# A change to a kernel

A Trainium2 kernel in raw Bass. Each change is traced through the code before it is run; then its result is given, and at the end why.

## The inputs

From the reference program:

~~~python
D_MODEL = 1024
BATCH = 1
SEQ = 256
DEPTH = 1
CHUNK = 64
EPS = 1e-6
ATTN_HEAD_DIM = 64
ATTN_WIDTH = D_MODEL // 2
ATTN_HEADS = ATTN_WIDTH // ATTN_HEAD_DIM
LEFT_CHUNKS = 8
BAND = (LEFT_CHUNKS + 1) * CHUNK
REL_CLIP = 128
N_REL = 2 * REL_CLIP + 1
DN_HEAD_DIM = 128
DN_WIDTH = D_MODEL - ATTN_WIDTH
DN_HEADS = DN_WIDTH // DN_HEAD_DIM
CONV_WIDTH = 4
MIX_WIDTH = ATTN_WIDTH + DN_WIDTH
IN_PROJ_WIDTH = 3 * ATTN_WIDTH + 4 * DN_WIDTH + 2 * DN_HEADS
PEER_HEADS = 8
PEER_KEY_DIM = 256
PEER_HALF = PEER_KEY_DIM // 2
N_KEYS = 128
N_EXPERTS = N_KEYS * N_KEYS
PEER_TOPK = 16
PEER_BLOCK = 128
HG_HEADS = 8
HG_DK = 128
HG_DV = 128
HG_KEY_WIDTH = HG_HEADS * HG_DK
HG_WIDTH = HG_HEADS * HG_DV
SB_HEADS = 16
SB_DH = 64
SB_WIDTH = SB_HEADS * SB_DH
SB_BLOCK = 128
FF_HIDDEN = (8 * D_MODEL + 3 * 256 - 1) // (3 * 256) * 256
IN_SPLITS = (HG_KEY_WIDTH, HG_KEY_WIDTH, HG_WIDTH, HG_WIDTH, SB_WIDTH, SB_WIDTH, SB_WIDTH, D_MODEL, D_MODEL)
IN_WIDTH = sum(IN_SPLITS)
def setup_inputs(seed=0):
    out = dict(first_inputs(seed))
    for name, value in second_inputs(seed + 1).items():
        if name != "x":
            out[name + "_2"] = value
    return out
def setup_inputs(seed=0):
    import zlib
    import numpy as np
    out = dict(_drawn_inputs(seed))
    spreads = {}
    factors = {'norm1_gain': 5.356,
     'attn_q_gain': 8.0,
     'attn_k_gain': 8.0,
     'attn_out_gain': 23.629,
     'dn_a_log': 3.118,
     'dn_out_gain': 7.685,
     'norm2_gain': 10.959,
     'peer_query_gain': 13.057,
     'norm1_gain_2': 3.928,
     'hg_out_norm_2': 107.8,
     'sb_q_norm_2': 40.235,
     'sb_k_norm_2': 36.854,
     'norm2_gain_2': 14.806}
    for name, (base, spread) in spreads.items():
        noise = np.random.default_rng([zlib.crc32(name.encode()), seed]).standard_normal(out[name].shape)
        drawn = base * np.exp(spread * noise) if base else spread * noise
        out[name] = jnp.asarray(drawn.astype(out[name].dtype))
    for name, factor in factors.items():
        out[name] = (out[name] * factor).astype(out[name].dtype)
    return out
~~~

## The kernel

This version passes the check below. Parts that the changes do not touch are left out, as marked.

~~~python
from contextlib import ExitStack
import concourse.bass as bass
from concourse import mybir
F32 = mybir.dt.float32
F32R = mybir.dt.float32r
U32 = mybir.dt.uint32
ALU = mybir.AluOpType
ACT = mybir.ActivationFunctionType
AX = mybir.AxisListType.X
P = 128
D = 1024
KT = D // P
S = 256
# ... lines 14 to 21 left out
O_CONST = 0
# ... lines 23 to 33 left out
class Stream:
# ... lines 35 to 37 left out
    def add(self, count, source, cols, turned=False):
# ... lines 39 to 52 left out
    def load(self, sp, n, rounds, j, seg):
        start, _, source, cols, _, _, _ = seg
# ... lines 55 to 60 left out
    def issue(self, sp, upto):
        for seg in self.segments:
            start, count = seg[0], seg[1]
            lo, hi = max(self.issued, start), min(upto, start + count)
# ... lines 65 to 79 left out
class Steps:
    def __init__(self, eng, sem, done=0):
        self.eng, self.sem, self.done = eng, sem, done
    def __call__(self, ins):
        self.done += 1
        ins.then_inc(self.sem, 1)
        self.eng.wait_ge(self.sem, self.done)
# ... lines 87 to 92 left out
        _, k, tokens = key
        return self.piece(k)[:, k if k < 2 else (k + 2) % 4, tokens]
def build(nc, A, out):
    with ExitStack() as ctx:
# ... lines 97 to 100 left out
        psf = ps[:, :, :].rearrange("p b n -> p (b n)")
# ... lines 102 to 109 left out
        def sem(name):
            stage_sems.append(nc.alloc_semaphore(name))
            return stage_sems[-1]
# ... lines 113 to 116 left out
        def at(off, *shape):
            n = 1
            for s in shape:
                n *= s
            v = lead[:, off:off + n] if off < O_R else mem[:, off - O_R:off - O_R + n]
            if len(shape) == 2:
                v = v.rearrange("p (a b) -> p a b", b=shape[1])
            elif len(shape) == 3:
                v = v.rearrange("p (a b c) -> p a b c", b=shape[1], c=shape[2])
            return v
        def wide(ap, n):
            return ap.unsqueeze(2).to_broadcast([ap.shape[0], ap.shape[1], n])
        ident = at(O_CONST, P)
        ones = at(O_CONST + 128, P)
        anti = at(O_CONST + 256, P)
        upper = at(O_CONST + 384, P)
# ... lines 133 to 269 left out
        def transposes(pe, pairs):
            for o, i in pairs:
                last = pe.transpose(o, i, ident[0:i.shape[0], 0:i.shape[0]])
            return last
        def turn_rows(pe, rows, s_t, b0=0):
            for q in range(4):
                transposes(pe, [(psf[:, b0 * 512 + (k * TT + tt) * P:b0 * 512 + (k * TT + tt + 1) * P],
                                 rows[:, tt, k * P:(k + 1) * P])
# ... lines 278 to 282 left out
        def turned_lo(dve, s_hi, s_lo, b0=0, o_hi=O_X_HI, o_lo=O_X_LO):
            for q in range(4):
                dve.wait_ge(s_hi, b0 + q + 1)
                hi, lo = (atr(o, KT * S)[:, q * 512:(q + 1) * 512] for o in (o_hi, o_lo))
                dve.tensor_tensor(lo, ps[:, b0 + q, :], hi.bitcast(F32), ALU.subtract).then_inc(s_lo, 1)
        x = at(O_R, TT, D)
        O_MODS = O_R + TT * D
        O_S = O_MODS + 6 * D
# ... lines 291 to 294 left out
        O_P1 = O_S + 3 * D
        N_P1 = 3 * 512 + 512
        p1 = at(O_P1, TT, N_P1)
        O_BA = O_P1 + TT * N_P1
        ba = at(O_BA, TT, 8)
        w_ba = at(O_BA + 16, KT, 8)
        O_CV = O_BA + 96
# ... lines 302 to 304 left out
        conv = at(O_S, 12, S)
# ... lines 306 to 316 left out
        gate_row = at(O_P1 + N_P1 + 512, 512)
        gate_bias = at(O_P1 + N_P1, 512)
# ... lines 319 to 353 left out
        def load_gate(eng, row):
            eng.wait_ge(s_grow, 16)
            eng.dma_start(row, gate_rows.to_broadcast([P, D])).then_inc(s_grow, 16)
        def norm_roots(act, rows, src, s_sq, s_src=None):
            for tt in range(TT):
                if s_src is not None:
                    act.wait_ge(s_src, tt + 1)
                act.activation(rows[:, tt, :], src[:, tt, :], ACT.Square, accum_out=tiny[:, tt:tt + 1]).then_inc(s_sq, 1)
# ... lines 362 to 365 left out
        class Norm:
            def __init__(self, tag, rows, src, scale, shift=None, full=None, bank0=4):
                self.bank0 = bank0
                self.rows, self.src, self.scale, self.shift, self.full = rows, src, scale, shift, full
                (self.s_inv, self.s_h, self.s_t, self.s_full, self.s_hi, self.s_lo) = (sem(f"{tag}_{n}") for n in (
                    "inverse", "rows", "transposed", "full", "hi", "lo"))
            def inverse(self, dve):
                dve.reciprocal(tiny[:, 4:6], tiny[:, 2:4]).then_inc(self.s_inv, 1)
                dve.wait_ge(self.s_inv, 1)
                dve.tensor_scalar(self.rows[:, 0, :], self.src[:, 0, :], tiny[:, 4:5], None, ALU.mult).then_inc(self.s_h, 1)
            def other_row(self, act):
                act.wait_ge(self.s_inv, 1)
                act.activation(self.rows[:, 1, :], self.src[:, 1, :], ACT.Identity, scale=tiny[:, 5:6]).then_inc(self.s_h, 1)
            def turn(self, pe):
                pe.wait_ge(self.s_h, TT)
                turn_rows(pe, self.rows, self.s_t, self.bank0)
# ... lines 382 to 388 left out
            def lo(self, dve, q):
# ... lines 390 to 406 left out
        class FirstNorm(Norm):
            def __init__(self, tag, rows, src, scale, shift, full, turned, first):
                super().__init__(tag, rows, src, scale, shift, full)
                self.turned, self.first = turned, first
                self.s_out, self.s_col = sem(f"{tag}_turned_out"), sem(f"{tag}_columns")
# ... lines 412 to 432 left out
        class Turn:
            def __init__(self, tag, rows):
                self.rows = rows
                self.s_t, self.s_hi, self.s_lo = (sem(f"{tag}_{n}") for n in ("transposed", "hi", "lo"))
# ... lines 437 to 440 left out
            def turn(self, pe):
                turn_rows(pe, self.rows, self.s_t, 4)
# ... lines 443 to 447 left out
            def lo(self, dve, q):
# ... lines 449 to 454 left out
        s_c, s_x, s_csil, s_ba_in, s_cols = (sem(n) for n in ("c_loaded", "x_loaded", "c_silu", "w_ba_loaded", "cols_loaded"))
        s_const, s_gain, s_pool = lasting_sem("constants"), lasting_sem("gains_loaded"), sem("pool_steps")
        s_xsq, s_xstd, s_first = sem("x_squares"), sem("x_std"), sem("scale_base")
        HA, DA = 8, 64
# ... lines 459 to 469 left out
        (s_par, s_ext, s_ext_out, s_bias, s_sq, s_sum, s_std, s_inv) = (sem("att_" + n) for n in (
            "params", "rel_extended", "rel_stored", "bias_loaded", "qk_squares", "qk_sums", "qk_std", "qk_inverse_std"))
        s_ba, s_bat, s_bank_v, s_bank_a = (sem("proj1_" + n) for n in (
            "ba_done", "ba_out", "bank_out_dve", "bank_out_act"))
        s_cw, s_cwo = sem("c_turned"), sem("c_turned_out")
        s_z3, s_bah, s_taps, s_tap, s_tapo, s_tap0, s_conv = (sem(n) for n in (
# ... lines 476 to 478 left out
        norm1 = FirstNorm("norm1", h, x, norm_scale, norm_shift, at(O_B + 4096, KT, S), at(O_P1, KT, S), scale_base)
# ... lines 480 to 483 left out
        with nc.Block() as block:
            n0, g0 = n_in
            @block.sync
            def _(sp):
                sp.dma_start(c_row, A["c"].to_broadcast([P, D])).then_inc(s_c, 16)
                sp.dma_start(x, A["x"][0].rearrange("(t p) d -> p t d", p=P)).then_inc(s_x, 16)
                st.issue(sp, SLOTS)
                sp.dma_start(ext[:, 0:NREL], A["attn_rel_bias"][0]).then_inc(s_par, 16)
                for i, name in enumerate(("attn_q_gain", "attn_k_gain")):
                    for rows in (slice(0, DA), slice(DA, P)):
                        sp.dma_start(qk_gain[rows, i:i + 1], A[name].rearrange("l d -> d l")).then_inc(s_par, 16)
                sp.dma_start(att_gain, A["attn_out_gain"].to_broadcast([P, 512])).then_inc(s_par, 16)
                st.issue(sp, n_in[0] + 2)
                load_fills(sp, 0, 4)
                st.issue(sp, n_in[0] + 6)
                load_fills(sp, 4, FILLS - 1)
                st.issue(sp, n_wout[0] + SLOTS)
            @block.gpsimd
            def _(pool):
                step = Steps(pool, s_pool)
                for m, v in ((ident, 0.0), (anti, 0.0), (ones, 1.0), (upper, 1.0), (strict_low, 1.0),
                             (strict_up, 1.0), (low, 1.0), (zeros, 0.0), (eps, EPS)):
                    step(pool.memset(m, v))
                for m, op, fill, base, pattern, mult in (
                        (ident, ALU.not_equal, 1.0, 0, -1, 1), (anti, ALU.not_equal, 1.0, -(P - 1), 1, 1),
                        (upper, ALU.is_ge, 0.0, 0, 1, -1), (strict_low, ALU.is_gt, 0.0, 0, -1, 1),
                        (strict_up, ALU.is_gt, 0.0, 0, 1, -1), (low, ALU.is_ge, 0.0, 0, -1, 1)):
                    step(pool.affine_select(out=m, in_=m, compare_op=op, fill=fill, base=base,
                                            pattern=[[pattern, P]], channel_multiplier=mult))
                pool.iota(iota, pattern=[[1, P]], base=0, channel_multiplier=0,
                          allow_small_or_imprecise_dtypes=True).then_inc(s_const, 1)
                pool.memset(conv_in[:, :, 0:LEAD], 0.0).then_inc(s_z3, 1)
                pool.wait_ge(s_ext, 1)
                pool.dma_start(rel_ext, ext).then_inc(s_ext_out, 16)
                pool.wait_ge(s_ext_out, 16)
                for blk in range(2):
                    src = bass.AP(rel_ext.tensor, 1 + P * blk, [[1, P], [384, HA], [1, P]])
                    pool.dma_start(bias_r[:, :, blk * P:(blk + 1) * P], src).then_inc(s_bias, 16)
                pool.wait_ge(s_bias, 32)
                pool.memset(bias_r[0:64, :, 0:64], NEG)
# ... lines 524 to 568 left out
            def add_tap(dve, step, j, i):
                if i == 1:
                    dve.wait_ge(s_tap0, 2 * j + 2)
                for t in range(4 * j, 4 * j + 4):
                    one = dve.scalar_tensor_tensor(out=conv[:, t, :], in0=conv_in[:, t, i:i + S],
                                                   scalar=taps[:, i * 12 + t:i * 12 + t + 1], in1=conv[:, t, :],
# ... lines 575 to 584 left out
            def _(dve):
# ... lines 586 to 614 left out
                step = Steps(dve, s_conv)
# ... lines 616 to 663 left out
            def _(act):
# ... lines 665 to 687 left out
                def first_taps(t, evacuated):
# ... lines 689 to 692 left out
                    for t in (t, t + 1):
                        one = act.activation(conv[:, t, :], conv_in[:, t, 0:S], ACT.Identity, scale=taps[:, t:t + 1])
                    one.then_inc(s_tap0, 1)
                def square(tt, first):
                    act.wait_ge(s_bank_v, 2 + first // HA)
                    act.wait_ge(s_bank_a, 8 + first // HA)
                    cols = slice(first * DA, (first + HA) * DA)
                    act.activation(squares[:, tt, cols], p1[:, tt, cols], ACT.Square).then_inc(s_sq, 1)
# ... lines 701 to 704 left out
                for s in range(3 * KT):
# ... lines 706 to 734 left out
                            v = p1[:, 1, hd * DA:(hd + 1) * DA]
                            act.activation(v, v, ACT.Identity, scale=tiny[:, 80 + hd:81 + hd])
                    elif s == 19:
                        act.wait_ge(unit_used, used_value(g0 + 2 * KT - 1))
                        empty(1, 5)
                    elif s == 20:
                        square(0, HA)
                        square(1, HA)
                    elif s == 22:
# ... lines 744 to 751 stand in the diff
        dn_gain = at(O_X_LO + 1040, P)
        gb = at(O_X_LO + 1184, 12, U)
        g_, beta_, gc_, eg_, egk_, tmp_, beg_ = (gb[:, i, :] for i in range(7))
        ab = ba.rearrange("p t (b h) -> p t b h", b=2)
        by_tile = lambda v: v.rearrange("p (t h) -> p t h", h=HD)
        g_wide = at(O_B + 2048, U, P)
        Dm, DT, gcB = (at(O_CV + i * 1024, U, P) for i in range(3))
        qk_roots = at(O_H, 2, 4 * S)
# ... lines 760 to 762 left out
        s_par_dn, s_silu, s_sq, s_ssum = (sem("dn_" + n) for n in ("params", "silu", "squares", "norms"))
        s_tr, s_ev_v, s_ev_a, s_sc, s_diff, s_exp, s_pt, s_ptv, s_o, s_on, s_osq, s_ostd, s_dv = (
            sem("att_" + n) for n in (
                "qk_transposed", "qkT_dve", "qkT_act", "scores", "shifted", "exp",
                "probs_transposed", "probT_dve", "heads", "out_rows", "out_squares", "out_std", "steps"))
        s_vtap, s_even = sem("dn_v_conv_steps"), sem("att_even_scores")
        s_gpre, s_ge, s_gl, s_g, s_gcm, s_ln, s_root = (sem("dn_" + n) for n in (
            "gate_sum", "gate_exp", "gate_ln", "gate", "cumulated", "norm_ln", "norm_roots"))
        with nc.Block() as block:
            @block.sync
            def _(sp):
                sp.dma_start(dn_par[:, 0:4], A["dn_a_log"].to_broadcast([P, 4])).then_inc(s_par_dn, 16)
# ... lines 775 to 780 stand in the diff
                vstep = Steps(dve, s_vtap)
                for b in range(0, 4, 2):
                    dve.wait_ge(s_tr, b + 1)
                    dve.tensor_scalar(qkT[:, 2 * b:2 * b + 2, :], ps[:, turn_bank[b], :].rearrange("p (a t) -> p a t", t=S),
                                      qk_gain[:, 0:1], None, ALU.mult).then_inc(s_ev_v, 1)
                dve.wait_ge(s_par_dn, 48)
                step(dve.tensor_tensor(by_tile(gc_), ab[:, :, 1, :], dn_par[:, 4:8].unsqueeze(1).to_broadcast([P, TT, HD]), ALU.add))
                step(dve.tensor_scalar(tmp_, gc_, -1.0, None, ALU.mult))
                dve.tensor_tensor(tmp_, tmp_, gc_, ALU.max).then_inc(s_gpre, 1)
                add_tap(dve, vstep, 2, 1)
                fill_mods(dve, 0, PE_SUMS[0])
                for half in range(2):
                    hs = slice(half * 4, half * 4 + 4)
# ... lines 794 to 801 left out
                    dve.tensor_scalar(less, less, -1.0, None, ALU.mult).then_inc(s_diff, 1)
# ... lines 803 to 809 left out
                step(dve.scalar_tensor_tensor(out=by_tile(g_), in0=by_tile(tmp_), scalar=-1.0,
                                              in1=dn_par[:, 8:12].unsqueeze(1).to_broadcast([P, TT, HD]),
# ... lines 812 to 824 left out
                for i in range(2):
                    v = conv[:, 4 * i:4 * i + 4, :].rearrange("p a t -> p (a t)")
# ... lines 827 to 830 left out
                dve.tensor_copy(gcB, psf[:, 2560:3584].rearrange("p (u t) -> p u t", t=P))
                dve.tensor_copy(gc_, ps[:, 7, 0:U])
# ... lines 833 to 838 left out
            def _(act):
                for b in range(1, 4, 2):
                    act.wait_ge(s_tr, b + 1)
                    act.activation(qkT[:, 2 * b:2 * b + 2, :], ps[:, turn_bank[b], :].rearrange("p (a t) -> p a t", t=S),
                                   ACT.Identity, scale=qk_gain[:, 1:2]).then_inc(s_ev_a, 1)
                act.activation(conv[:, 0:8, :], conv[:, 0:8, :], ACT.Silu).then_inc(s_silu, 1)
                act.activation(zsil, zsil, ACT.Silu)
                act.wait_ge(s_gpre, 1)
                act.activation(tmp_, tmp_, ACT.Exp, scale=-1.0).then_inc(s_ge, 1)
                act.wait_ge(s_par_dn, 48)
                act.activation(dn_par[:, 8:12], dn_par[:, 0:4], ACT.Exp).then_inc(s_ge, 1)
                act.activation(by_tile(beta_), ab[:, :, 0, :], ACT.Exp, scale=-1.0).then_inc(s_ge, 1)
                for half in range(2):
                    act.wait_ge(s_diff, half + 1)
                    for hd in range(half * 4, half * 4 + 4):
                        b0, n = score_bank[half], hd % 4
                        for i, (a, b, v) in enumerate(((0, P, ps[:, b0 + 2, n * P:(n + 1) * P]),
                                                       (P, 384, ps[:, b0 + n % 2, n // 2 * S:(n // 2 + 1) * S]))):
                            n = i * 8 + hd
                            one = act.activation(prob[:, hd, a:b], v, ACT.Exp, bias=tiny[:, 96 + n:97 + n],
                                                 accum_out=tiny[:, 112 + n:113 + n])
                    one.then_inc(s_exp, 1)
                    if half == 0:
                        act.wait_ge(s_silu, 1)
                        act.activation(at(O_H, 8 * S), conv[:, 0:8, :].rearrange("p a t -> p (a t)"), ACT.Square).then_inc(s_sq, 1)
                act.wait_ge(s_ge, 1)
                act.activation(tmp_, tmp_, ACT.Ln, bias=1.0).then_inc(s_gl, 1)
                for i in range(2):
                    act.wait_ge(s_ssum, i + 1)
                    act.activation(qk_roots[:, i, :], psf[:, 3072:4096], ACT.Ln, bias=eps).then_inc(s_ln, 1)
                for i in range(2):
                    act.wait_ge(s_ln, i + 1)
                    act.activation(qk_roots[:, i, :], qk_roots[:, i, :], ACT.Exp, scale=-0.5).then_inc(s_root, 1)
# ... lines 872 to 879 left out
            def _(pe):
# ... lines 881 to 889 left out
                def products(half):
                    def product(n, second):
                        hd = 4 * half + n
                        rows = slice(hd % 2 * DA, hd % 2 * DA + DA)
                        m = hd // 4 * 4 + hd // 2 % 2
                        q, k = qkT[rows, m, :], qkT[rows, m + 2, :]
# ... lines 896 to 909 left out
                for b in range(4):
                    transposes(pe, [(ps[:, turn_bank[b], j * S + tt * P:j * S + (tt + 1) * P],
                                     p1[:, tt, (b % 2 * 4 + b // 2 * 2 + j) * P:(b % 2 * 4 + b // 2 * 2 + j + 1) * P])
                                    for j in range(2) for tt in range(TT)]).then_inc(s_tr, 1)
# ... lines 914 to 940 left out
                            mm = pe.matmul(o, probT[:, 3 * hd + tt + j, :],
                                           p1[:, j, 2 * 512 + hd * DA:2 * 512 + (hd + 1) * DA],
                                           start=j == 0, stop=j == tt)
                mm.then_inc(s_o, 1)
                pe.wait_ge(s_g, 1)
                pe.wait_ge(s_ln, 2)
                pe.matmul(ps[:, 7, 0:U], upper, g_, start=True, stop=True)
                for u in range(U):
                    mm = pe.matmul(psf[:, 2560 + u * P:2560 + (u + 1) * P], g_wide[:, u, :], upper, start=True, stop=True)
# ... lines 950 to 961 stand in the diff
        kdec = at(O_X_LO + 512, HD, P)
        assert O_C + 8 * 1024 <= WORDS
# ... lines 964 to 987 stand in the diff
                    sp.dma_start(gate_bias[h * 64:h * 64 + 1, :].rearrange("o (k p) -> o k p", p=P),
                                 A["b_ada"][:, 2 * KT + 4 * h:2 * KT + 4 * h + 4].rearrange("p (o k) -> o k p", o=1))\
                        .then_inc(s_gbias, 16)
# ... lines 991 to 1009 stand in the diff
                kt = psf[:, 2048:3072].rearrange("p (u t) -> p u t", t=P)
                for u in range(U):
                    act.activation(kbg[:, u, :], kt[:, u, :], ACT.Identity, scale=beg_[:, u:u + 1])
                act.wait_ge(s_gexp, 3)
                for u in range(HD):
                    act.activation(kdec[:, u, :], kt[:, u, :], ACT.Identity, scale=egk_[:, u:u + 1])
                act.activation(conv[:, 8:12, :], conv[:, 8:12, :], ACT.Silu)
                act.wait_ge(s_mod, PE_SUMS[1])
                act.copy(gate_row, ps[:, 7, :])
            @block.vector
            def _(dve):
                step = Steps(dve, s_dv)
                step(dve.tensor_tensor(Dm, wide(gc_, P), gcB, ALU.subtract))
                dve.tensor_scalar(DT, Dm, -1.0, 0.0, ALU.mult, ALU.min).then_inc(s_diff, 1)
                dve.wait_ge(s_diff, 1)
                dve.tensor_tensor(egk_[:, 0:HD], gcB[:, 0:HD, P - 1], gc_[:, 0:HD], ALU.subtract)
                dve.tensor_scalar(Dm, Dm, 0.0, None, ALU.min).then_inc(s_diff, 1)
# ... lines 1027 to 1034 stand in the diff
                gram = psf[:, 0:1024].rearrange("p (u t) -> p u t", t=P)
# ... lines 1036 to 1047 stand in the diff
                    for u in range(U):
                        c, hd = divmod(u, HD)
                        q, k = conv[:, hd, c * P:(c + 1) * P], conv[:, 4 + hd, c * P:(c + 1) * P]
                        mm = pe.matmul(psf[:, b * 1024 + u * P:b * 1024 + (u + 1) * P], k, (k, q)[b], start=True, stop=True)
                mm.then_inc(s_kk, 1)
                transposes(pe, [(psf[:, 2048 + u * P:2048 + (u + 1) * P], conv[:, 4 + u % HD, u // HD * P:(u // HD + 1) * P])
                                for u in range(U)]).then_inc(s_tk, 1)
                gate_sums(pe)
        def half_columns(v, i, which):
# ... lines 1057 to 1059 left out
        s_osq2 = sem("delta_out_squares")
        s_vt, s_vb, s_gb = (sem(n) for n in ("dn_v_turned", "dn_v_scaled", "gate1_spread"))
        s_C, s_xp, s_xe, s_y, s_T, s_gz, s_diag = (sem("inv_" + n) for n in (
            "level_part", "x_product", "x_copied", "update_product", "updated", "gain_gate", "diagonal_set"))
        (s_u, s_ue, s_uT, s_w, s_wT, s_st, s_ste, s_wS, s_vn, s_o, s_oe, s_std, s_dv) = (sem("delta_" + n) for n in (
            "u", "u0_copied", "u1_copied", "w", "w_copied", "state", "state_copied", "w_state", "v_new", "out",
            "out_sums", "out_std", "steps"))
        with nc.Block() as block:
            @block.sync
            def _(sp):
                load_fills(sp, PE_SUMS[1] + FILLS, 3 * KT)
            @block.gpsimd
            def _(pool):
                for i in range(6):
                    if i == 4:
                        pool.wait_ge(s_T, 2)
                    elif i > 4:
                        pool.wait_ge(s_xp, 2 * (i - 4))
                    pool.tensor_tensor(Cm[i % 4], L, lev[:, i:i + 1, 0:HP].to_broadcast([P, U, HP]), ALU.mult)\
                        .then_inc(s_C, 1)
                for tt in range(TT):
                    z3 = zsil[:, tt, :].rearrange("p (h d) -> p h d", d=P)
                    one = pool.tensor_tensor(z3, z3, dn_gain.unsqueeze(1).to_broadcast([P, HD, P]), ALU.mult)
                one.then_inc(s_gz, 1)
            @block.tensor
            def _(pe):
                def blocks(bank, u, left, right):
                    for rows, _ in ends:
                        mm = pe.matmul(ps[rows, bank, u % 4 * HP:(u % 4 + 1) * HP], left[rows, :], right[rows, :],
                                       start=True, stop=True)
                    return mm
                transposes(pe, [(psf[:, 3072 + u * P:3072 + (u + 1) * P], conv[:, 8 + u % HD, u // HD * P:(u // HD + 1) * P])
                                for u in range(U)]).then_inc(s_vt, 1)
                for a in range(2):
                    pe.wait_ge(s_C, 1)
                    for u in range(4 * a, 4 * a + 4):
                        mm = blocks(4 + a, u, Cm[0][:, u, :], unit_blocks[:, 0, :])
# ... lines 1097 to 1111 left out
                for u in range(U):
                    mm = pe.matmul(ps[0:HP, 0, u * HP:(u + 1) * HP], LOW[HP:P, u, :], TI[HP:P, u, :], start=True, stop=True)
                mm.then_inc(s_xp, 1)
                pe.wait_ge(s_xe, 11)
                for u in range(U):
                    mm = pe.matmul(ps[0:HP, 2, u * HP:(u + 1) * HP], T[0:HP, u, :], XL[0:HP, u, :], start=True, stop=True)
# ... lines 1118 to 1121 left out
                for u in range(U):
                    mm = pe.matmul(psf[:, u * P:(u + 1) * P], TI_all[:, u, :], vb[:, u, :], start=True, stop=True)
# ... lines 1124 to 1131 left out
                for hd in range(HD):
                    mm = pe.matmul(ps[:, 5, hd * P:(hd + 1) * P], AT[:, hd, :], vnew[:, hd, :], start=True, stop=True)
# ... lines 1134 to 1140 left out
                for hd in range(HD):
                    pe.matmul(ps[:, 6, hd * P:(hd + 1) * P], qgT[:, hd, :], state[:, hd, :], start=True, stop=False)
                    mm = pe.matmul(ps[:, 6, hd * P:(hd + 1) * P], AT[:, HD + hd, :], vnew[:, HD + hd, :],
# ... lines 1144 to 1146 left out
                pe.wait_ge(s_gbias, 32)
# ... lines 1148 to 1153 left out
            def _(act):
                for i in range(1, 6):
                    for a in range(2):
# ... lines 1157 to 1159 left out
                        act.copy(XC[:, 4 * a:4 * a + 4, :], ps[:, a, 0:256].rearrange("p (u t) -> p u t", t=HP)).then_inc(s_xe, 1)
                    if i < 5:
                        act.wait_ge(s_vt, 1)
                        for u in (2 * i - 2, 2 * i - 1):
                            one = act.activation(vb[:, u, :], psf[:, 3072 + u * P:3072 + (u + 1) * P], ACT.Identity,
# ... lines 1165 to 1167 left out
                act.copy(XL[0:HP, :, :], ps[0:HP, 0, :].rearrange("p (u t) -> p u t", t=HP)).then_inc(s_xe, 1)
                for rows, cols in ends:
                    act.copy(TI_all[rows, :, cols], TI[rows, :, :]).then_inc(s_diag, 1)
# ... lines 1171 to 1188 left out
            def _(dve):
                step = Steps(dve, s_dv)
# ... lines 1191 to 1203 left out
                dve.tensor_scalar(TI_all[0:HP, :, HP:P], ps[0:HP, 2, :].rearrange("p (u t) -> p u t", t=HP), -1.0, None,
# ... lines 1205 to 1208 left out
                dve.tensor_copy(vnew[:, HD:U, :], ps[:, 1, :].rearrange("p (u t) -> p u t", t=P)).then_inc(s_uT, 1)
# ... lines 1210 to 1215 left out
                dve.tensor_tensor(vnew[:, HD:U, :], vnew[:, HD:U, :], ps[:, 4, :].rearrange("p (u t) -> p u t", t=P),
# ... lines 1217 to 1228 left out
        def rows_stage(tag, seg, chunks, upto, left, dve_part, turn=None, act_after=None, first=None, last=None, beside=None):
            s_steps, s_rows = sem(f"{tag}_steps"), sem(f"{tag}_rows_done")
            units = UPC * chunks
            n0, g0 = seg
            with nc.Block() as block:
                @block.sync
                def _(sp):
                    st.issue(sp, upto)
                    if last:
                        last(sp)
                @block.tensor
                def _(pe):
                    def half(i, tt):
                        k, c = divmod(i, 2)
                        return three(pe, ps[:, 2 * tt + c, :], [a[:, k, tt * P:(tt + 1) * P] for a in left],
                                     [w[(g0 + i) % BUFFERS] for w in (w_hi, w_lo)], k == 0, k == units // 2 - 1)
                    if turn:
                        turn.turn(pe)
                    for i in range(units - 4):
                        if turn and i % 2 == 0:
                            turn.await_k(pe, i // 2)
                        await_unit(pe, g0 + i, 0)
                        if i == 0 and first:
                            pe.wait_ge(s_steps, TT)
                        half(i, 0)
                        half(i, 1).then_inc(unit_used, 1)
                    for i in range(units - 4, units):
                        if turn and i % 2 == 0:
                            turn.await_k(pe, i // 2)
                        await_unit(pe, g0 + i, 0)
                        mm = half(i, 0)
                    mm.then_inc(s_rows, 1)
                    for i in range(units - 4, units):
                        half(i, 1).then_inc(unit_used, 1)
                @block.scalar
                def _(act):
                    if turn:
                        norm_his(act, turn, seg)
                    for i in range(AHEAD if turn else 0, units):
                        split_hi(act, n0 + i // UPC, g0 + i, i % UPC, 0)
                    if act_after:
                        act_after(act)
                @block.vector
                def _(dve):
                    step = Steps(dve, s_steps)
                    if first:
                        first(dve, step)
                    if turn:
                        norm_los(dve, turn, seg)
                    for i in range(AHEAD if turn else 0, units):
                        split_lo(dve, n0 + i // UPC, g0 + i, i % UPC, 0)
                        if beside:
                            beside(dve, i)
                    for tt in range(TT):
                        if tt == 0:
                            dve.wait_ge(s_rows, 1)
                        else:
                            dve.wait_ge(unit_used, used_value(g0 + units - 1))
                        dve_part(dve, step, tt)
        def product_rows(tt, j=0):
            return psf[:, j * 2048 + tt * D:j * 2048 + (tt + 1) * D]
        O_TMP = O_C
        s_xsum, s_xsq = sem("x1_rows"), sem("x1_squares")
# ... lines 1292 to 1297 left out
        s_cols = sem("mods_added")
        def mods_beside_rows(dve, i):
            if i in (5, 7, 9):
                fill_mods(dve, TAIL_SUMS + (i - 5) // 2, TAIL_SUMS + (i - 3) // 2)
            elif i == 12:
                cols = mod_cols[:, 3 * KT:5 * KT]
                dve.wait_ge(s_mod, 3 * KT)
                dve.tensor_tensor(cols, cols, mod_bias[:, 3 * KT:5 * KT], ALU.add).then_inc(s_cols, 1)
# ... lines 1306 to 1314 left out
        s_sp = sem("x_stored")
# ... lines 1316 to 1338 left out
        (s_ld, s_qa, s_qv, s_sq, s_std, s_qn, s_kt, s_kto, s_t, s_tv, s_ta, s_sc, s_scv, s_sca, s_dv) = (
            sem("query_" + n) for n in (
                "params", "rows_act", "rows_dve", "squares", "std", "normed", "keys_transposed", "keysT", "transposed",
                "qT_dve", "qT_act", "scores", "scores_dve", "scores_act", "steps"))
        norm2 = Norm("norm2", h, x, norm_scale, norm_shift, at(O_P1, KT, S))
        with nc.Block() as block:
            @block.gpsimd
            def _(pool):
                nc.clear_and_free_semaphores(first_sems)
            @block.sync
            def _(sp):
                sp.dma_start(x_spill, at(O_R, TT * D)).then_inc(s_sp, 16)
                sp.dma_start(keys[:, 0, :], A["peer_sub_keys_1"][0]).then_inc(s_ld, 16)
                sp.dma_start(keys[:, 1, :], A["peer_sub_keys_2"][0]).then_inc(s_ld, 16)
                sp.dma_start(q_gain, A["peer_query_gain"].to_broadcast([P, KD])).then_inc(s_ld, 16)
                st.issue(sp, n_down[0] + SLOTS)
                sp.wait_ge(s_sp, 16)
# ... lines 1356 to 1388 left out
            def _(dve):
                step = Steps(dve, s_dv)
# ... lines 1391 to 1418 left out
            def _(act):
                def roots(c):
                    act.wait_ge(s_qa, c + 1)
                    act.wait_ge(s_qv, c + 1)
                    for i in range(4):
                        tt, hd, n = i // 2, 2 * c + i % 2, 4 * c + i
                        act.activation(at(O_Q - 4096 + n * KD, KD), qrows[:, tt, hd * KD:(hd + 1) * KD], ACT.Square,
                                       accum_out=tiny[:, n:n + 1]).then_inc(s_sq, 1)
                    act.wait_ge(s_sq, 4 * c + 4)
                    act.activation(tiny[:, 32 + 4 * c:36 + 4 * c], tiny[:, 4 * c:4 * c + 4], ACT.Sqrt, bias=eps,
                                   scale=1.0 / KD).then_inc(s_std, 1)
                def beside(c, u):
                    if c and u == 6:
                        roots(c - 1)
                norm_his(act, norm2, n_query)
                split_groups(act, split_hi, 4, n_query, 4, lambda c: act.copy(
                    qrows[:, 1, c * 512:(c + 1) * 512], ps[:, c % 2 * 4 + 1, :]).then_inc(s_qa, 1), beside, AHEAD)
                roots(3)
                for b in range(1, 8, 2):
                    act.wait_ge(s_t, b + 1)
                    act.copy(qT[:, 2 * b:2 * b + 2, :], ps[:, b, :].rearrange("p (a t) -> p a t", t=S)).then_inc(s_ta, 1)
                for b in range(1, 8, 2):
                    act.wait_ge(s_sc, b + 1)
                    act.copy(score[:, 4 * b:4 * b + 4, :], ps[:, b, :].rearrange("p (a t) -> p a t", t=P)).then_inc(s_sca, 1)
# ... lines 1443 to 1453 left out
        (s_G, s_st, s_route, s_dv, s_e, s_gn, s_t, s_pt, s_o1, s_o2, s_gm, s_ge) = (sem("experts_" + n) for n in (
# ... lines 1455 to 1459 left out
        (s_xsum, s_xsq, s_ld, s_rd0, s_rd1, s_pr, s_ah, s_al, s_rows, s_udv) = (sem("up_" + n) for n in (
# ... lines 1461 to 1463 left out
        s_late, s_gate, s_gt, s_gtc, s_grow = (sem(n) for n in (
# ... lines 1465 to 1471 left out
        with nc.Block() as block:
            @block.gpsimd
            def _(pool):
                nc.clear_and_free_semaphores(query_sems)
                store_gate(pool)
                load_gate(pool, gate2)
            @block.sync
            def _(sp):
                st.issue(sp, n_up[0] + 24)
                sp.wait_ge(s_pr, 12)
                for i in range(KT):
                    load_late(sp, i)
                    st.issue(sp, n_up[0] + 26 + 2 * i)
                st.issue(sp, n_in2a[0])
                sp.wait_ge(s_pr, 10)
                sp.dma_start(at(O_R + TT * D, TT * D), x_spill).then_inc(s_ld, 16)
                st.issue(sp, n_in2a[0] + SLOTS)
            @block.tensor
            def _(pe):
# ... lines 1491 to 1499 left out
                for c in range(DG):
                    if c >= 2:
                        pe.wait_ge(s_G, c - 1)
                    for k in range(KT):
# ... lines 1504 to 1506 left out
                        for m in range(4):
                            ms = slice(m * P, (m + 1) * P)
# ... lines 1509 to 1513 left out
                        if u == KT * GATE0 - 2:
                            pe.wait_ge(s_gn, 1)
                            transposes(pe, [(psf[:, 2048 + (i * TT + tt) * P:2048 + (i * TT + tt + 1) * P],
# ... lines 1517 to 1543 left out
            def _(act):
                def gelu(c):
# ... lines 1546 to 1548 left out
                    act.activation(staged, psf[:, c % 2 * 1024:(c % 2 + 1) * 1024], ACT.Gelu).then_inc(s_G, 1)
# ... lines 1550 to 1565 left out
                for u in range(KT * DG):
# ... lines 1567 to 1571 left out
                    if u == KT * GATE0 - 5:
                        act.wait_ge(s_route, 1)
                        act.activation(pickT[:, 2, :], pickT[:, 2, :], ACT.Exp).then_inc(s_e, 1)
# ... lines 1575 to 1597 left out
            def _(dve):
# ... lines 1599 to 1670 left out
                for u in range(KT * DG):
# ... lines 1672 to 1683 left out
                    if u == KT * GATE0 + 1:
                        dve.wait_ge(s_t, 1)
                        dve.tensor_copy(at(O_PICKS, 3 * S), psf[:, 2048:2048 + 3 * S]).then_inc(s_pt, 1)
# ... lines 1687 to 1730 left out
        O_W = O_P2 + TT * N_P2
        norm3 = Norm("norm1_2", h, x, gain_cols[:, 2, :])
        HH = 8
        NB = HH * S
# ... lines 1735 to 1740 left out
        lev = at(O_W + 5 * NB + HH * P, 7, P)
# ... lines 1742 to 1764 left out
        (s_bank_v, s_bank_a, s_par, s_lv, s_lt, s_lm, s_le, s_sg, s_f, s_kx, s_ln, s_scan, s_zero) = (
            sem("proj2_" + n) for n in (
                "bank_out_dve", "bank_out_act", "params", "level_steps", "logits_transposed", "logits_shifted",
                "logits_exp", "sigmoids", "forget", "inputs", "log_forget", "cumulated", "scores_zero"))
        s_lb = sem("proj2_logits_out")
        (s_d, s_e, s_z, s_m, s_p, s_dv, s_cross, s_o, s_oc, s_osq, s_ostd, s_oinv, s_gate) = (
            sem("hgrn_" + n) for n in (
                "exponents", "exps", "scaled", "level_product", "level_taken", "steps", "cross_copied", "out", "out_copied",
                "out_squares", "out_std", "out_inverse", "out_gate"))
        (s_col, s_sq, s_sum, s_std, s_rstd, s_qkn, s_tr, s_ev_v, s_ev_a, s_sc, s_zc, s_abs, s_exp, s_sln, s_sp, s_r, s_df,
         s_w, s_wm, s_h, s_hc, s_sig) = (
            sem("stick_" + n) for n in (
# ... lines 1777 to 1779 left out
        with nc.Block() as block:
# ... lines 1781 to 1783 left out
            def _(sp):
                sp.dma_start(logits, A["lb_logits_2"].rearrange("l (k p) -> (l k) p", p=P)).then_inc(s_par, 16)
                sp.dma_start(hg_col, A["hg_out_norm_2"]).then_inc(s_par, 16)
                for i, name in enumerate(("sb_q_norm_2", "sb_k_norm_2")):
                    sp.dma_start(qk_col[:, i, :], A[name]).then_inc(s_par, 16)
                st.issue(sp, n_sbo[0] + SLOTS)
            @block.gpsimd
            def _(pool):
                nc.clear_and_free_semaphores(expert_sems)
                level_masks(pool, lev, 7, s_lv, True)
                pool.memset(sT, 0.0).then_inc(s_zero, 1)
            @block.tensor
            def _(pe):
# ... lines 1797 to 1847 left out
                def turn(j):
# ... lines 1849 to 1857 left out
                    for b in range(4):
# ... lines 1859 to 1863 left out
                        transposes(pe, pairs).then_inc(s_tr, 1)
# ... lines 1865 to 1970 left out
            def _(dve):
# ... lines 1972 to 2006 left out
                def exponents(i, part):
# ... lines 2008 to 2011 left out
                    s_ = 1 << i
# ... lines 2013 to 2025 left out
                def take(i):
                    dve.wait_ge(s_m, i + 1)
                    if i == 0:
                        dve.wait_ge(s_zero, 1)
                        step(dve.copy_predicated(sT, ident.bitcast(U32).unsqueeze(1).to_broadcast([P, 2 * HH, P]),
                                                 psf[:, 2048:4096].rearrange("p (u t) -> p u t", t=P)))
                    else:
                        s_ = 1 << (i - 1)
# ... lines 2034 to 2053 left out
                def take_qk(j):
                    for b in (0, 2):
                        dve.wait_ge(s_tr, 4 * j + b + 1)
# ... lines 2057 to 2122 left out
                for v in range(V_S, V_W):
# ... lines 2124 to 2129 left out
                    elif s == 3:
                        dve.wait_ge(s_m, 9)
                        dve.tensor_copy(cross, psf[:, 2048:3072].rearrange("p (u t) -> p u t", t=P)).then_inc(s_cross, 1)
                    elif s == 5:
                        dve.wait_ge(s_o, 1)
                        dve.tensor_copy(p2[:, 0, 0:D], psf[:, 2048:3072]).then_inc(s_oc, 1)
# ... lines 2136 to 2190 left out
            def _(act):
# ... lines 2192 to 2197 left out
                def inputs(u):
# ... lines 2199 to 2202 left out
                    elif u == 7:
                        act.wait_ge(s_lm, 1)
                        act.activation(lbT[:, 0:2, :], lbT[:, 0:2, :], ACT.Exp).then_inc(s_le, 1)
# ... lines 2206 to 2224 left out
                def take_qk(j):
                    for b in (1, 3):
                        act.wait_ge(s_tr, 4 * j + b + 1)
# ... lines 2228 to 2241 left out
                def exp_part(j):
                    act.wait_ge(s_abs, j + 1)
                    act.activation(spl[j % 2], spl[j % 2], ACT.Exp, scale=-1.0).then_inc(s_exp, 1)
# ... lines 2245 to 2247 left out
                def weights(j):
                    act.wait_ge(s_df, j + 1)
                    act.activation(zT[j % 2], zT[j % 2], ACT.Exp).then_inc(s_w, 1)
# ... lines 2251 to 2260 left out
                for v in range(V_H, V_S):
                    unit(v)
                    i, r = divmod(v - V_H, KT)
                    if r == 3:
                        act.wait_ge(s_d, 2 * i + 2)
                        act.activation(Z[i % ZB], Z[i % ZB], ACT.Exp).then_inc(s_e, 1)
# ... lines 2267 to 2273 left out
                for v in range(V_S, V_W):
# ... lines 2275 to 2281 left out
                    elif s == 5:
                        act.wait_ge(s_o, 1)
                        act.copy(p2[:, 1, 0:D], psf[:, 3072:4096]).then_inc(s_oc, 1)
# ... lines 2285 to 2341 left out
        s_xsum, s_xsq = sem("x3_rows"), sem("x3_squares")
# ... lines 2343 to 2349 left out
        s_ga, s_prod, s_fh, s_fl = (sem("ff_" + n) for n in ("gate", "hidden", "hidden_hi", "hidden_lo"))
        s_rows, s_res, s_out = sem("ff_out_rows_done"), sem("result"), sem("stored")
# ... lines 2352 to 2357 left out
            def _(sp):
                st.issue(sp, n_ffo[0] + 11)
                for tt in range(TT):
                    sp.wait_ge(s_res, tt + 1)
                    sp.dma_start(out[0, tt * P:(tt + 1) * P, :], x[:, tt, :]).then_inc(s_out, 16)
                sp.wait_ge(s_out, 16 * TT)
# ... lines 2364 to 2392 left out
            def _(act):
                def evacuate(c):
                    if c <= GA:
                        n = 4 if c < GA else 2
                        act.activation(ff[:, 4 * c:4 * c + n, :], ps[:, c % 2 * 4:c % 2 * 4 + n, 0:S], ACT.Silu)\
                            .then_inc(s_ga, 1)
                    if c > GA:
                        high(c - 1)
                def high(c):
                    act.wait_ge(s_prod, c - GA + 1)
                    n, skip = (4, 0) if c > GA else (2, 2)
                    t = 4 * c + skip - FT
                    act.copy(ff_hi.piece(t), ff[:, t:t + n, :]).then_inc(s_fh, 1)
                norm_his(act, norm4, n_ffi)
                split_groups(act, split_hi, 4, n_ffi, FG, evacuate, done=AHEAD, last=False)
                for i in range(FU):
                    split_hi(act, n_o + i // UPC, g_o + i, i % UPC, 0)
                    if i in (1, 3):
                        high(FG - 2 + i // 2)
# ... lines 2412 to 2481 left out
~~~

## The check

Each version is built for the chip and then run in the instruction-level simulator with its race detector on. The run must end, and the outputs must be finite and agree with the reference within bounds. A version can fail by a data race, a semaphore race, a deadlock, NaN or inf, wrong values, a read of memory that it has not written, or a refusal by the build. The simulator fills memory that was never written with NaN and refuses most reads of bytes that still belong to an earlier tile.

## Change 1, to the kernel above

~~~diff
--- before.py
+++ after.py
@@ -744,8 +744,25 @@
                         root(HA)
                 act.wait_ge(unit_used, used_value(g0 + KT * 3 - 1))
                 empty(1, 6)
+        def level_masks(pool, masks, levels, sem_steps, flip):
+            step = Steps(pool, sem_steps)
+            step(pool.memset(masks, 0.0))
+            for i in range(levels):
+                s_ = 1 << i
+                v = masks[:, i, :].rearrange("p (b h r) -> p b h r", h=2, r=s_)[:, :, 1 if flip else 0, :]
+                step(pool.memset(v, 1.0))
+                lo = 0 if flip else s_
+                step(pool.affine_select(out=v, in_=v, compare_op=ALU.is_ge, fill=0.0, base=-lo,
+                                        pattern=[[-2 * s_, P // (2 * s_)], [0, s_]], channel_multiplier=1))
+                step(pool.affine_select(out=v, in_=v, compare_op=ALU.is_ge, fill=0.0, base=lo + s_ - 1,
+                                        pattern=[[2 * s_, P // (2 * s_)], [0, s_]], channel_multiplier=-1))
         HD = 4
         U = TT * HD
+        HP = P // 2
+        ends = ((slice(0, HP), slice(0, HP)), (slice(HP, P), slice(HP, P)))
+        lev = at(O_P1, 6, P)
+        unit_blocks = at(O_P1 + 6 * P, 1, HP)
+        s_lv, s_upper = sem("dn_level_steps"), sem("dn_upper_decay")
         O_H = O_MODS
         zsil = p1[:, :, 3 * 512:4 * 512]
         dn_par = at(O_X_LO + 1024, 16)
@@ -775,6 +792,13 @@
                 sp.dma_start(dn_par[:, 4:8], A["dn_dt_bias"].to_broadcast([P, 4])).then_inc(s_par_dn, 16)
                 sp.dma_start(dn_gain, A["dn_out_gain"].to_broadcast([P, P])).then_inc(s_par_dn, 16)
                 load_fills(sp, FILLS - 1, PE_SUMS[0] + FILLS)
+            @block.gpsimd
+            def _(pool):
+                pool.wait_ge(s_tr, 4)
+                level_masks(pool, lev, 6, s_lv, False)
+                for rows, cols in ends:
+                    pool.tensor_copy(unit_blocks[rows, 0, :], ident[rows, cols])
+                pool.tensor_copy(lev[HP:P, :, 0:HP], lev[HP:P, :, HP:P])
             @block.vector
             def _(dve):
                 step = Steps(dve, s_dv)
@@ -950,12 +974,10 @@
                 mm.then_inc(s_gcm, 1)
         O_C = O_B + 512
         kbg, vb = (at(O_C + i * 1024, U, P) for i in range(2))
-        HP = P // 2
         T, TI = (at(O_C + 2 * 1024 + i * 512, U, HP) for i in range(2))
         TI_all = at(O_C + 3 * 1024, U, P)
         XC, XL = (at(O_C + 4 * 1024 + i * 512, U, HP) for i in range(2))
         L, LOW = (at(O_C + 5 * 1024 + i * 512, U, HP) for i in range(2))
-        ends = ((slice(0, HP), slice(0, HP)), (slice(HP, P), slice(HP, P)))
         AT = at(O_C + 6 * 1024, U, P)
         vnew = at(O_C + 7 * 1024, U, P)
         wT = at(O_X_LO, HD, P)
@@ -964,24 +986,10 @@
         Cm = [at(O_H + i * 512, U, HP) for i in range(4)]
         state = at(O_X_HI, HD, P)
         qgT = at(O_X_HI + 512, HD, P)
-        lev = at(O_P1, 6, P)
-        unit_blocks = at(O_P1 + 6 * P, 1, HP)
-        (s_zero, s_gbias, s_lv, s_gexp, s_diff, s_dexp, s_beg, s_tk, s_kk, s_L, s_dv) = (sem("dn_" + n) for n in (
-            "inverse_cleared", "gate_bias_loaded", "level_steps", "gate_exps", "differences", "decays", "beta_decay",
+        (s_zero, s_gbias, s_gexp, s_diff, s_dexp, s_beg, s_tk, s_kk, s_L, s_dv) = (sem("dn_" + n) for n in (
+            "inverse_cleared", "gate_bias_loaded", "gate_exps", "differences", "decays", "beta_decay",
             "k_transposed", "grams", "lower", "steps"))
         with nc.Block() as block:
-            def level_masks(pool, masks, levels, sem_steps, flip):
-                step = Steps(pool, sem_steps)
-                step(pool.memset(masks, 0.0))
-                for i in range(levels):
-                    s_ = 1 << i
-                    v = masks[:, i, :].rearrange("p (b h r) -> p b h r", h=2, r=s_)[:, :, 1 if flip else 0, :]
-                    step(pool.memset(v, 1.0))
-                    lo = 0 if flip else s_
-                    step(pool.affine_select(out=v, in_=v, compare_op=ALU.is_ge, fill=0.0, base=-lo,
-                                            pattern=[[-2 * s_, P // (2 * s_)], [0, s_]], channel_multiplier=1))
-                    step(pool.affine_select(out=v, in_=v, compare_op=ALU.is_ge, fill=0.0, base=lo + s_ - 1,
-                                            pattern=[[2 * s_, P // (2 * s_)], [0, s_]], channel_multiplier=-1))
             @block.sync
             def _(sp):
                 for h in range(2):
@@ -991,19 +999,18 @@
                 load_fills(sp, PE_SUMS[0] + FILLS, PE_SUMS[1] + FILLS)
             @block.gpsimd
             def _(pool):
-                level_masks(pool, lev, 6, s_lv, False)
-                for rows, cols in ends:
-                    pool.tensor_copy(unit_blocks[rows, 0, :], ident[rows, cols])
-                pool.tensor_copy(lev[HP:P, :, 0:HP], lev[HP:P, :, HP:P])
                 pool.memset(TI_all[HP:P, :, 0:HP], 0.0).then_inc(s_zero, 1)
+                pool.wait_ge(s_zero, 1)
+                pool.wait_ge(s_dexp, 2)
+                pool.affine_select(out=DT, in_=DT, compare_op=ALU.is_ge, fill=0.0, base=0, pattern=[[0, U], [1, P]],
+                                   channel_multiplier=-1).then_inc(s_upper, 1)
             @block.scalar
             def _(act):
                 act.activation(eg_, gc_, ACT.Exp).then_inc(s_gexp, 1)
                 act.activation(qgT, gcB[:, HD:U, :], ACT.Exp).then_inc(s_gexp, 1)
-                act.wait_ge(s_diff, 1)
-                act.activation(DT, DT, ACT.Exp).then_inc(s_dexp, 1)
                 act.wait_ge(s_diff, 2)
                 act.activation(Dm, Dm, ACT.Exp).then_inc(s_dexp, 1)
+                act.activation(DT, DT, ACT.Exp).then_inc(s_dexp, 1)
                 act.activation(egk_[:, 0:HD], egk_[:, 0:HD], ACT.Exp).then_inc(s_gexp, 1)
                 act.wait_ge(s_tk, 1)
                 act.wait_ge(s_beg, 1)
@@ -1027,8 +1034,6 @@
                 dve.wait_ge(s_gexp, 1)
                 dve.tensor_tensor(beg_, beta_, eg_, ALU.mult).then_inc(s_beg, 1)
                 dve.wait_ge(s_dexp, 1)
-                step(dve.tensor_tensor(DT, DT, upper.unsqueeze(1).to_broadcast([P, U, P]), ALU.mult))
-                dve.wait_ge(s_dexp, 2)
                 step(dve.tensor_tensor(Dm, Dm, strict_low.unsqueeze(1).to_broadcast([P, U, P]), ALU.mult))
                 step(dve.tensor_tensor(Dm, Dm, wide(beta_, P), ALU.mult))
                 dve.wait_ge(s_kk, 1)
@@ -1036,12 +1041,13 @@
                 for rows, cols in ends:
                     dve.tensor_tensor(L[rows, :, :], gram[rows, :, cols], Dm[rows, :, cols], ALU.mult)
                 dve.tensor_tensor(LOW[HP:P, :, :], gram[HP:P, :, 0:HP], Dm[HP:P, :, 0:HP], ALU.mult).then_inc(s_L, 1)
-                dve.tensor_tensor(AT, psf[:, 1024:2048].rearrange("p (u t) -> p u t", t=P), DT, ALU.mult).then_inc(s_L, 1)
-                dve.wait_ge(s_gexp, 2)
-                step(dve.tensor_tensor(qgT, qgT, conv[:, 0:4, P:S], ALU.mult))
                 dve.wait_ge(s_zero, 1)
                 dve.tensor_copy(T, unit_blocks.to_broadcast([P, U, HP]))
                 dve.tensor_copy(TI, unit_blocks.to_broadcast([P, U, HP]))
+                dve.wait_ge(s_gexp, 2)
+                step(dve.tensor_tensor(qgT, qgT, conv[:, 0:4, P:S], ALU.mult))
+                dve.wait_ge(s_upper, 1)
+                dve.tensor_tensor(AT, psf[:, 1024:2048].rearrange("p (u t) -> p u t", t=P), DT, ALU.mult).then_inc(s_L, 1)
             @block.tensor
             def _(pe):
                 for b in range(2):
~~~

### Trace

1. The hunks in order.
 - Hunk 1 puts `level_masks`, `HP`, `ends`, `lev`, `unit_blocks`, `s_lv` and the new `s_upper` before the attention block.
 - Hunk 2 adds a gpsimd body there. It waits `s_tr` >= 4, then writes `lev` and `unit_blocks`.
 - Hunks 3 and 4 delete the old definitions and the old tuple entry of `s_lv`.
 - Hunk 5 strips the mask work from the gate block's pool and adds an `affine_select` on `DT` with `s_upper`. ACT now exponentiates `Dm` first and `DT` second.
 - Hunk 6 removes the DVE multiply of `DT` by `upper` and the DVE wait for `s_dexp` 2.
 - Hunk 7 reorders the `T`/`TI` copies, `qgT` and `AT`, and adds the wait on `s_upper`.

2. Names and scope. `lev = at(O_P1, 6, P)` needs only `O_P1` and `P`, and `unit_blocks` needs `HP`, defined three lines above it. `sem("dn_level_steps")` leaves the later tuple together with its string, so ten names face ten strings: inverse_cleared, gate_bias_loaded, gate_exps, differences, decays, beta_decay, k_transposed, grams, lower, steps. The targets s_zero, s_gbias, s_gexp, s_diff, s_dexp, s_beg, s_tk, s_kk, s_L, s_dv match one by one. The later proj2 call to `level_masks` still finds the function in `build`, and its `s_lv` has another name string. One semaphore is added. The total cannot be formed from the printed lines.

3. Bytes of `lev` in the attention block. `p1` is [TT, N_P1] with N_P1 = 2048. `lev` takes words 0 to 767 of token tile 0 and `unit_blocks` takes 768 to 831. Those are q columns 0 to 511 and k columns 512 to 831 of tile 0. Can the transposes still be reading them? Group b reads column blocks `b % 2 * 4 + b // 2 * 2 + j`: b=0 reads 0,1; b=1 reads 4,5; b=2 reads 2,3; b=3 reads 6,7. Each group ends in `.then_inc(s_tr, 1)`, so the fourth increment is group 3. The Trainium skill (TensorE page) states that matmuls start and complete in program order, and a transpose is a matmul there. So `pool.wait_ge(s_tr, 4)` puts every one of these reads before the memset.

4. Other users of that region in the block. The probability product reads `p1[:, j, 2 * 512 + hd * DA:...]`, columns 1024 to 1535. `zsil` is 1536 to 2047. `gate_bias` starts at O_P1 + N_P1 and `gate_row` at O_P1 + N_P1 + 512, both in token tile 1. The q/k squares belong to the previous block. The ACT squares go to `at(O_H, 8 * S)`, with O_H = O_MODS, and `conv` at O_S occupies 3072 words ending exactly at O_P1. None touches words 0 to 831 of tile 0. The evacuation of the attention heads lies in left-out lines; whether it stages rows in `p1` is not printed. Rows that had to survive into the old gate block could not lie there, because the old code overwrote it; a temporary inside the attention block is not excluded.

5. Order inside the new pool body. `Steps` waits after every memset and select: step 1 clears `lev`, then three steps per level, 1 + 3*6 = 19. For level 0, s_ = 1 and v has 64 blocks of 1; for level 3, 8 blocks of 8; for level 5, 2 blocks of 32. The shapes agree with `[[-2 * s_, P // (2 * s_)], [0, s_]]`. The last select is waited for before the copy of `lev[HP:P, :, HP:P]` into `lev[HP:P, :, 0:HP]`. That copy has disjoint source and target columns on the same partitions, so each Q7 core uses only its own rows. The `unit_blocks` copies read `ident`, written in the first block, and write disjoint row halves. Nothing here needs another core's rows.

6. Are the unsignalled copies visible to DVE in the gate block? DVE reads `unit_blocks` for `T` and `TI`. Formerly `s_zero` came from a memset behind the copies; now that memset is in a later Block, still behind them. The boundary orders them as well. The printed code hands data over this way: `dve.tensor_copy(gcB, ...)` ends the DVE body without an increment, and ACT's `act.activation(qgT, gcB[:, HD:U, :], ACT.Exp)` reads it in the next block before any wait. A checked version that ends clean with a race detector on requires the Block exit to order engines' finished work. The same exit covers the pool copies, and the fourth block's pool reads of `lev`.

7. Differences and exponentials. DVE computes `Dm`, then `DT` with `s_diff` 1, waits for it, writes `egk_`, and clamps `Dm` with `s_diff` 2. ACT waits `s_diff` 2, which implies both. First increment of `s_dexp`: `Dm`. Second: `DT`. DVE waits 1 and multiplies `Dm` by `strict_low`, the correct tensor for value 1. The pool waits 2 and touches `DT`, correct for value 2. Both increments come from ACT, whose queue the Trainium skill (TensorE page) calls strict FIFO, so value 1 cannot mean `DT`. ACT's `egk_` exponential still follows the `s_diff` 2 wait.

8. Values of the select. `base=0`, pattern `[[0, U], [1, P]]`, `channel_multiplier=-1` keep elements with t - p >= 0. `upper` itself is built with pattern 1, multiplier -1, base 0 and `is_ge`, so the kept set is identical. The shape [P, 8, 128] matches the two pattern counts. `DT` is exp of a value at most 0, finite, so replacing a multiply by 0 with a fill of 0.0 changes nothing. `DT` is in SBUF at O_CV + 1024, legal for GpSimd, and no PSUM operand is involved.

9. Who reads `DT` afterwards? `AT` does, after `dve.wait_ge(s_upper, 1)`; the increment is attached to the select itself. Its PSUM input, words 1024 to 2047 (banks 2 and 3), was complete at `s_kk` 1, because that increment sits on the last matmul of b = 1. PE then writes 2048 to 3071 (banks 4, 5) with the transposes. ACT's final gate copy reads bank 7, which matches `gate_sums`; that helper's body is left out. The later `AT` read meets no printed writer of banks 2 and 3. `s_L` still gets two increments, LOW first and AT second.

10. The moved `T` and `TI` copies. They cover O_C + 2048 to O_C + 3071. `L` and `LOW` start at O_C + 5120, `TI_all` at O_C + 3072, `kbg` at O_C. `g_wide` = O_B + 2048 overlaps `T` (O_C is O_B + 512), but its reader is the matmul in the preceding block. The `qgT` product keeps its own `s_gexp` 2 wait before reading ACT's exponential. `unit_blocks` is complete by step 6.

11. Cycles. Gate block: DVE gives `s_diff` 2 with no wait on pool or ACT; ACT gives `s_dexp` 2; pool gives `s_upper`; DVE finishes. `s_zero` is raised before pool's wait on `s_dexp`, so DVE's `s_zero` wait, ahead of `s_upper`, is met. In the attention block pool depends only on PE's four groups, and nobody waits for pool. No cycle forms.

12. Weighing. No printed line yields a fault. The riskiest access is the early write of `lev` over q/k columns of `p1`, closed by `pool.wait_ge(s_tr, 4)` against the transposes. Left over are hidden temporaries in the attention block's omitted lines. The forecast is that the version passes.

Verdict before the run: it passes the check (chance of passing: 86 in 100).

### Result

The version passed the check. It also gave the right result on a Trainium2 chip.

## Why change 1 passed

A near version failed with a data race:

~~~text
RaceCondition: Serialization hazard (Pool instruction with Q7 core 0 writing SBUF partitions 64-79 then Pool instruction with Q7 core 4 writing SBUF partitions 64-79): the earlier instruction is Pool instruction #49 and engine Pool is only synchronized with Pool instructions through #48 when the current instruction issues; two Q7 cores both reading, or both writing, the same 16 SBUF partitions at the same time can corrupt data and hang the Pool engine (seen on trn2 hardware). Make the Pool engine wait for the earlier instruction's completion before it issues the current one.
Earlier instruction:
[cut]
~~~

From that version to this one:

~~~diff
--- before.py
+++ after.py
@@ -1001,4 +1001,5 @@
             def _(pool):
                 pool.memset(TI_all[HP:P, :, 0:HP], 0.0).then_inc(s_zero, 1)
+                pool.wait_ge(s_zero, 1)
                 pool.wait_ge(s_dexp, 2)
                 pool.affine_select(out=DT, in_=DT, compare_op=ALU.is_ge, fill=0.0, base=0, pattern=[[0, U], [1, P]],
~~~

The place most likely to break is the new Pool pair. `pool.memset(TI_all[HP:P, :, 0:HP], 0.0)` starts at partition 64, so its core 0 writes partitions 64-79. `affine_select(out=DT, ...)` starts at partition 0, so there core 4 serves the same 16 partitions. The bytes differ, but the message's rule concerns two cores reading or two cores writing the same partitions at once, even in different buffers.

`pool.wait_ge(s_zero, 1)` waits for the memset's own increment before the select issues. The near version lacked only that line. Its wait on `s_dexp` follows ACT's exponentials and says nothing about the memset. The message names core 0, then core 4, on partitions 64-79. The earlier instruction's text is cut, so the memset as instruction #49 is likely, and the one-line difference supports it. The rule comes from the message; the GPSIMD page adds that consecutive Pool instructions are no barrier between cores.

In the attention block the last start-0 select is followed by a wait from `Steps`. The copies after it keep one mapping on the upper partitions: both that touch rows 64 and up start at 64. The kernel before the change had no start-0 Pool instruction after the memset in that block.

The remaining order holds: `s_tr` 4 precedes the early masks, `s_dexp` 2 precedes the select, and `s_upper` precedes `AT`.

The trace in hindsight. The forecast was right, but no step tested the deciding pair. Step 1 left out the new `pool.wait_ge(s_zero, 1)`, and step 11 used `s_zero` only for the cycle check.

Step 5 is false in "Nothing here needs another core's rows": the `lev` copy starts at 64, so its core 0 reads partitions 64-79, which core 4 wrote in the selects. The wait in `Steps` covers it.

Step 12 calls the early write of `lev` the riskiest access and never weighs the memset and select pair, which the near run shows breaking without its wait.

Step 6 inferred the Block exit's ordering. It is false in saying that `dve.tensor_copy(gcB, ...)` ends the DVE body: the copy into `gc_` is printed after it, and lines 833 to 838 are left out, so the printed lines do not show that no increment follows. Step 4 left hidden temporaries open; step 2 left the semaphore total open. The pass settles these for this version.

To carry over. When a change puts two Pool instructions with different start partitions next to each other, map Q7 cores from each operand's start and look for a completion wait between them wherever different cores meet the same 16 partitions, even in different buffers.
